# A change to a kernel

A Trainium2 kernel in Tile. Each change is traced through the code before it is run; then its result is given, and at the end why.

## The inputs

From the reference program:

~~~python
D_MODEL = 2048
BATCH = 1
SEQ = 512
DEPTH = 1
N_MIXERS = 4
PLE_DIM = 256
EPS = 1e-6
BLOCK = 128
SWA_HEADS = 32
SWA_KV_HEADS = 4
SWA_HEAD_DIM = 64
SWA_GROUP = SWA_HEADS // SWA_KV_HEADS
SWA_WIDTH = SWA_HEADS * SWA_HEAD_DIM
SWA_KV_WIDTH = SWA_KV_HEADS * SWA_HEAD_DIM
WINDOW = 128
REL_BUCKETS = 32
REL_MAX_DIST = 128
CONV_WIDTH = D_MODEL
CONV_TAPS = 3
SSM_WIDTH = D_MODEL
SSM_GROUP = 16
SSM_STATE = 64
SSM_GROUPS = SSM_WIDTH // SSM_GROUP
DT_MIN = 1e-3
DT_MAX = 1e-1
FOX_HEADS = 32
FOX_HEAD_DIM = 64
FOX_WIDTH = FOX_HEADS * FOX_HEAD_DIM
kernel_name = 'hybrid_swa_conv_s5_fox_trunk'
~~~

The reference program's inputs, by name, type and shape:

~~~text
x: float32 [1, 512, 2048]
p: float32 [1, 1, 512, 256]
norm_g: float32 [1, 2048]
final_g: float32 [2048]
rel_bias: float32 [32, 32]
swa_w_in: float32 [1, 2048, 4608]
swa_w_out: float32 [1, 2048, 2048]
swa_sinks: float32 [1, 32]
conv_w_in: float32 [0, 2048, 8192]
conv_kernel: float32 [0, 3, 2048]
conv_w_out: float32 [0, 2048, 2048]
ssm_w_in: float32 [0, 2048, 4096]
ssm_lam_re: float32 [0, 128, 64]
ssm_lam_im: float32 [0, 128, 64]
ssm_log_dt: float32 [0, 128]
ssm_b_re: float32 [0, 128, 64, 16]
ssm_b_im: float32 [0, 128, 64, 16]
ssm_c_re: float32 [0, 128, 16, 64]
ssm_c_im: float32 [0, 128, 16, 64]
ssm_d: float32 [0, 2048]
ssm_w_glu: float32 [0, 2048, 4096]
ssm_b_glu: float32 [0, 4096]
ssm_w_out: float32 [0, 2048, 2048]
fox_w_in: float32 [0, 2048, 8192]
fox_w_fg: float32 [0, 2048, 32]
fox_b_fg: float32 [0, 32]
fox_w_out: float32 [0, 2048, 2048]
ple_proj: float32 [1, 256, 2048]
ple_norm: float32 [1, 2048]
ple_gate: float32 [1, 2048, 2048]
~~~

## The kernel

This version passes the check below. Parts that the changes do not touch are left out, as marked.

~~~python
from contextlib import ExitStack
from functools import partial as partial_of
import numpy as np
import concourse.bass as bass
import concourse.tile as tile
from concourse import mybir
from concourse.masks import make_identity
from concourse._compat import with_exitstack
F32 = mybir.dt.float32
F32R = mybir.dt.float32r
AF = mybir.ActivationFunctionType
ALU = mybir.AluOpType
AX = mybir.AxisListType
PSUM = bass.MemoryType.PSUM
D = 2048
S = 512
P = 128
KC = D // P
NB = S // P
HEADS = 32
KVH = 4
HD = 64
PAIRS = HEADS // 2
TWOS = PAIRS // 2
HB = P // 2
UNITS = S // HB
QB = P // 4
KEYS = P + QB
BUCKETS = 32
MAX_DIST = 128
WINDOW = 128
PLE = 256
EPS = 1e-6
MASKED = -3.0e38
TOEP = 384
WARM = 24
XW = S + 1 + 768
def bucket_of(dist):
    exact = BUCKETS // 2
    d = np.maximum(dist, 1).astype(np.float32)
    large = exact + (
        np.log(d / exact) / np.log(MAX_DIST / exact) * (BUCKETS - exact)
    ).astype(np.int32)
    large = np.minimum(large, BUCKETS - 1)
    return np.where(dist < exact, dist, large).astype(np.int32)
@with_exitstack
def trunk_kernel(ctx: ExitStack, tc: tile.TileContext, a: dict):
    nc = tc.nc
    def pool(name, bufs=1, **kw):
        return ctx.enter_context(tc.tile_pool(name=name, bufs=bufs, **kw))
# ... lines 51 to 54 left out
    others = {"s": banks_s.enter_context(tc.tile_pool(name="psum_s", bufs=2, space=PSUM))}
    pn = const.tile([P, KC], F32, name="pn")
# ... lines 57 to 60 left out
    more = mid.enter_context(tc.tile_pool(name="more", bufs=KC // 2))
    def quarter(name):
        return whole.tile([P, 4, S], F32, tag="quarter", name=name)
    def bank(name, tag):
        return others.get(tag, psum).tile([P, 512], F32, tag=tag, name=name)
    WE = 1024
    class Weights:
        def __init__(self, ahead):
            self.srcs, self.ahead, self.raw, self.made = [], ahead, [], []
            self.todo, self.asked, self.apart = [], 0, False
        def add(self, src):
            self.srcs.append(src)
        def load(self, upto):
            for i in range(len(self.raw), upto):
                self.raw.append(wpool.tile([P, WE], F32, tag="wraw", name=f"wraw{i}"))
                nc.sync.dma_start(self.raw[i], self.srcs[i])
        def _make(self, i):
            self.load(min(i + 2, len(self.srcs)))
            raw = self.raw[i]
            hi = wpool.tile([P, WE], F32R, tag="whi", name=f"whi{i}")
            lo = wpool.tile([P, WE], F32R, tag="wlo", name=f"wlo{i}")
            nc.scalar.copy(hi, raw)
            nc.vector.tensor_sub(lo, raw, hi.bitcast(F32))
            self.made.append(tuple(t.rearrange("p (k c) -> p k c", k=8) for t in (hi, lo)))
        def get(self, i):
            while self.asked <= min(i + self.ahead, len(self.srcs) - 1):
                self.todo.append(partial_of(self._make, self.asked))
                self.asked += 1
            while self.todo and not (self.apart and i < len(self.made)):
                self.todo.pop(0)()
            return self.made[i]
    W = Weights(ahead=2)
    def mm3(ps, sh, sl, mh, ml, first, last, more=False):
        nc.tensor.matmul(ps, sh, mh, start=first, stop=False, skip_group_check=more)
        nc.tensor.matmul(ps, sh, ml, start=False, stop=False, skip_group_check=more)
        nc.tensor.matmul(ps, sl, mh, start=False, stop=last, skip_group_check=more)
    sinkb = const.tile([P, TWOS], F32, name="sinkb")
    ident = const.tile([P, P], F32, name="ident")
    make_identity(nc, ident)
    warm = const.tile([P, 1], F32, tag="one", name="warm")
    nc.vector.memset(warm, 1.0)
    nc.scalar.activation(warm, warm, AF.Sqrt)
    ones = nc.const_aps.tensor(1.0, [P, P], mybir.dt.bfloat16)
    warm_ps = bank("warm_ps", "o")
    for _ in range(WARM):
        nc.tensor.matmul(warm_ps[:, :P], ones, ones, start=True, stop=True)
    xh, xl = [], []
    q_ps = {t: bank(f"qps{t}", "p") for t in range(2)}
    blank = quarter("blank")[:, 0, : P // 2]
    nc.vector.memset(blank, 0.0)
    zeros = blank.bitcast(mybir.dt.bfloat16)
    row_of_ones = nc.const_aps.tensor(1.0, [P, S], mybir.dt.bfloat16)
    for t in range(2):
        nc.tensor.matmul(q_ps[t], zeros, row_of_ones, start=True, stop=False, skip_group_check=True)
    kt_ps = [bank(f"ktps{t}", "s") for t in range(2)]
    v_ps = [bank(f"vps{t}", "ttoo"[t]) for t in range(NB)]
    rstd1 = const.tile([P, NB], F32, name="rstd1")
    ssq1 = const.tile([P, NB], F32, tag="sums", name="ssq1")
    def run(gen):
        for _ in gen:
            pass
    def rsqrt_mean(out, ssq, n, nm):
        w = out.shape[-1]
        of = nm if w == 1 else "r"
        ms, rt, y, t = (
            const.tile([P, 1 if w == 1 else NB], F32, tag=f"{v}_{of}", name=f"{v}_{nm}")[:, :w]
# ... lines 127 to 129 left out
        nc.scalar.activation(rt, ms, AF.Sqrt)
        yield
        nc.vector.reciprocal(y, rt)
        nc.vector.tensor_mul(t, y, y)
        nc.vector.tensor_mul(t, t, ms)
        nc.vector.tensor_scalar(t, t, -0.5, 1.5, op0=ALU.mult, op1=ALU.add)
        nc.vector.tensor_mul(out, y, t)
    q_at = {int(0.5 + 3.516 * (c // 2)) - 3 + c % 2: c for c in range(2, PAIRS)}
    kinds, g = [], 0
    for m in range(2 * PAIRS - 2):
        if m in q_at:
            kinds.append(("q", q_at[m]))
        else:
            kinds.append(("g", g))
# ... lines 144 to 147 left out
    kvq = mid.enter_context(tc.tile_pool(name="kvq", bufs=1))
    rb = kvq.tile([P, S], F32, name="rb")
    pre = ExitStack()
    start_pool = pre.enter_context(tc.tile_pool(name="start", bufs=3))
    front = ExitStack()
    for k in range(KC):
# ... lines 154 to 159 left out
        both = start_pool.tile([P, 2 * 768], F32R, tag="w0s", name=f"w0s{k}")
        high_at, low_at = {512: 0, 0: 256, 256: 512}, {256: 768, 0: 1024, 512: 1280}
        def part_of(at, c, n=256):
            return both[:, at[c] : at[c] + n]
        def two_of(at):
            return both[:, min(at[0], at[256]) : max(at[0], at[256]) + 256].rearrange("p (n c) -> p n c", n=2)
        half = S // 2
        xw = start_pool.tile([P, XW], F32, tag="xw", name=f"xw{k}")
        parts = {0: (0, 2 * half + 1, XW), 1: (0, 3 * half + 1, XW)}.get(k, (0, XW))
        for c0, c1 in zip(parts, parts[1:]):
            nc.sync.dma_start(xw[:, c0:c1], a["first"][k][:, c0:c1])
        xr = xw[:, : 2 * (2 * half + 1)].rearrange("p (n c) -> p n c", n=2)[:, :, :half]
        g1 = xw[:, half : half + 1]
        w_at = {512: half + 1, 0: 3 * half + 1, 256: 4 * half + 1}
        room = acts if k < KC // 2 else more
        h = room.tile([P, S], F32R, tag="ah", name=f"xh{k}")
        l = room.tile([P, S], F32R, tag="al", name=f"xl{k}")
        h2, l2 = (v.rearrange("p (n c) -> p n c", n=2) for v in (h, l))
        def high(n=slice(0, 2)):
            nc.scalar.mul(h2[:, n], xr[:, n], g1)
        def low(n=slice(0, 2)):
            nc.vector.scalar_tensor_tensor(
                out=l2[:, n], in0=xr[:, n], scalar=g1, in1=h2[:, n].bitcast(F32), op0=ALU.mult, op1=ALU.subtract
            )
        def weights(c, n, cast):
            src = xw[:, w_at[c] : w_at[c] + n]
            to, rest = part_of(high_at, c, n), part_of(low_at, c) if n == 256 else two_of(low_at)[:, ::-1]
            cast(to, src)
            if n > 256:
                src, to = src.rearrange("p (n c) -> p n c", n=2), two_of(high_at)
            nc.vector.tensor_sub(rest, src, to.bitcast(F32))
# ... lines 191 to 238 left out
        if 3 <= k < 3 + NB:
            t = k - 3
            xn = quarter(f"xn{t}").rearrange("p k t -> p (k t)")
            nc.sync.dma_start(xn, a["x"][t * P : (t + 1) * P, :])
            nc.scalar.activation(xn, xn, AF.Square, accum_out=ssq1[:, t : t + 1])
        if k == 9:
            run(rsqrt_mean(rstd1, ssq1, D, "r1"))
            rdram = tc.dram_tile([NB, P], F32, name="rdram")
            nc.gpsimd.dma_start(rdram.rearrange("t p -> p t"), rstd1)
            nc.gpsimd.dma_start(rb, rdram.rearrange("t p -> (t p)").partition_broadcast(P))
        if k == 10:
            for h in range(4):
                nc.sync.dma_start(sinkb[QB * h : QB * h + QB], a["sinks"][h].partition_broadcast(QB))
            nc.sync.dma_start(pn, a["ple_norm"])
    W.load(3)
    W.get(0)
    Q = {}
    def evac_q(c, ps, to=None):
        to = ps if to is None else to
        d, u = divmod(c, 2)
        if u == 0:
            Q[d] = kvq.tile([P, S // QB, 4, QB], F32R, tag="q", name=f"q{d}", bufs=2)
        halves = slice(0, 64), slice(64, 128)
        def scaled():
            nc.vector.scalar_tensor_tensor(out=to, in0=ps, scalar=HD ** -0.5, in1=rb, op0=ALU.mult, op1=ALU.mult)
        def split(low):
            for e in range(2):
                src = to[halves[e]].rearrange("p (s q) -> p s q", q=QB)
                hi, lo = Q[d][halves[e], :, 2 * u + e], Q[d][halves[1 - e], :, 2 * u + e]
                if low:
                    nc.vector.tensor_sub(lo, src, hi.bitcast(F32))
                else:
                    nc.scalar.copy(hi, src)
        return scaled, partial_of(split, False), partial_of(split, True)
    during = ExitStack()
# ... lines 274 to 276 left out
        )
    )
    misc = quarter("misc")
    first_q = [evac_q(c, q_ps[c], misc[:, 3 * c]) for c in range(2)]
    for part in (first_q[0][0], first_q[1][0], *first_q[0][1:], *first_q[1][1:]):
        part()
    kt = [kvq.tile([P, S], F32, name=f"kt{t}") for t in range(2)]
    K = {}
    def make_key(h):
        t, e = divmod(h, 2)
        k = K[h] = kvq.tile([P, S // QB, 2, QB], F32R, tag="k", name=f"k{h}", bufs=2)
        same = slice(64 * e, 64 * e + 64)
        def part(low):
            src = kt[t][same].rearrange("p (j k) -> p j k", k=QB)
            for o in (slice(0, 64), slice(64, 128)):
                if low:
                    nc.vector.tensor_sub(k[o, :, 1], src, k[same, :, 0].bitcast(F32))
                else:
                    nc.scalar.copy(k[o, :, 0], src)
        return partial_of(part, False), partial_of(part, True)
    heads = lambda v: v.rearrange("p (h d) -> p h d", h=KVH)
    V = [kvq.tile([P, KVH, 2, HD], F32R, name=f"V{t}") for t in range(NB)]
    def split(dst, v):
        return (
            lambda: nc.scalar.copy(dst[:, :, 0, :], heads(v)),
            lambda: nc.vector.tensor_sub(dst[:, :, 1, :], heads(v), dst[:, :, 0, :].bitcast(F32)),
        )
    nc.vector.tensor_mul(kt[0], kt_ps[0], rb)
    for part in make_key(0):
        part()
    nc.vector.tensor_mul(kt[1], kt_ps[1], rb)
    full = quarter("values").rearrange("p k (t c) -> p (k t) c", t=2)
    values = [full[:, t] for t in range(NB)]
# ... lines 310 to 331 left out
    spsum = mid.enter_context(tc.tile_pool(name="psum_w", bufs=1, space=PSUM))
    operands = mid.enter_context(tc.tile_pool(name="operands", bufs=1, reuse_waits="tile"))
    apool = mid.enter_context(tc.tile_pool(name="attn", bufs=1, reuse_waits="tile"))
    U, T, PT, O, gates, biases = {}, {}, {}, {}, {}, {}
    DV = operands.tile([P, NB - 1, 2, KVH * 2 * HD], F32R, name="DV")
    twice = operands.tile([P, KVH * 2 * HD], F32R, name="twice")
    def spread_first():
        src = V[0][:HB].rearrange("p h l d -> p (h l d)").bitcast(F32)
        for o in range(2):
            nc.sync.dma_start(twice[HB * o : HB * o + HB].bitcast(F32), src)
    diffs = {}
    def make_diff(n):
        if n == 1:
            diffs["all"] = quarter("diffs").rearrange("p k t -> p (k t)")
        w = KVH * HD
        v = values[0] if n == 3 else diffs["all"][:, 3 * S + (n - 1) * w : 3 * S + n * w]
        lower, upper = slice(0, HB), slice(HB, P)
        nc.gpsimd.tensor_sub(v[lower], values[n][lower], values[n - 1][lower])
        nc.gpsimd.tensor_sub(v[upper], values[n - 1][upper], values[n][upper])
        dst = diffs["all"][:, (n - 1) * S : n * S].bitcast(F32R)
        diffs[n] = split(dst.rearrange("p (h l d) -> p h l d", h=KVH, l=2), v)
    def spread_diff(n):
        src = diffs["all"][:, (n - 1) * S : n * S]
        for b in range(2):
            for o in range(2):
                nc.sync.dma_start(DV[HB * o : HB * o + HB, n - 1, b].bitcast(F32), src[HB * b : HB * b + HB])
    def first_chores(i, step):
        if step == 0 and i < NB - 1:
            make_diff(i + 1)
        if step == 0 and i == 1:
            spread_first()
        if step and 1 <= i < NB:
            diffs[i][step - 1]()
        if step == 2 and 1 <= i - 1 < NB:
            spread_diff(i - 1)
        if step and 1 <= i - 2 < NB:
            split(V[i - 2], values[i - 2])[step - 1]()
    def load_bias(d):
        biases[d] = apool.tile([P, KEYS], F32, tag="bias", name=f"bias{d}", bufs=2)
        for h in range(4):
            src = bass.AP(
                tensor=tdram.tensor, offset=tdram.offset + (4 * d + h) * TOEP + P - QB, ap=[[1, QB], [1, KEYS]]
            )
            nc.sync.dma_start(biases[d][QB * h : QB * h + QB], src)
    def scores(i):
        d, g = divmod(i, UNITS)
        if g == 4 and d + 1 < TWOS:
            load_bias(d + 1)
        of_keys = K[d // 2].rearrange("p j l k -> p (j l k)")
        s_ps = spsum.tile([P, 2, S], F32, tag="w", name=f"s{i}")
        number = [min(2 * g + u + 1, 5) * QB for u in range(2)]
        for u in range(2):
            first, n = max(2 * g + u - 4, 0), number[u]
            st = Q[d][:, 2 * g + u].rearrange("p h q -> p (h q)")
            nc.tensor.matmul(s_ps[:, u, : 2 * n], st, of_keys[:, first * 2 * QB : (first * QB + n) * 2], start=True, stop=True)
        W = KEYS + 2
        t = apool.tile([P, 2, W], F32, tag="t", name=f"t{i}", bufs=3)
        at = t[:, 0, 0:1]
        def two(of, stride, n):
            return bass.AP(tensor=at.tensor, offset=at.offset + of, ap=[at.ap[0], [stride, 2], [1, n]])
        def by_block(out, u, n):
            of = s_ps[:, u, : 2 * n].rearrange("p (j l k) -> p l j k", l=2, k=QB)
            return out.rearrange("p (j k) -> p j k", k=QB), of[:, 0], of[:, 1]
        late = QB if g >= 2 else 0
        seen = [t[:, 0, 0 : P + 1], t[:, 1, 1 + late : P + 2 + late] if late else t[:, 1, 0 : P + 1]]
        near = P if g else HB
        if g == 0:
            seen = [v[:, : near + 1] for v in seen]
        both = two(0, W + 1 + late if late else W, near + 1)
        pr = [t[:, u, 1 + late * u : 1 + late * u + near] for u in range(2)]
        nc.gpsimd.tensor_copy(two(0, W + W - 1 if late else W, 1), sinkb[:, d : d + 1].unsqueeze(1).to_broadcast([P, 2, 1]))
        for u, n in enumerate(number):
            if n < near:
                nc.gpsimd.memset(t[:, u, 1 + n : 1 + near], MASKED)
        yield
        bias = biases[d][:, ::-1]
        if g < 2:
            for u, n in enumerate(number):
                blocks_of, high, low = by_block(t[:, u, 1 : 1 + n], u, n)
                nc.vector.tensor_add(blocks_of, high, bias[:, KEYS - n :].rearrange("p (j k) -> p j k", k=QB))
            for u, n in enumerate(number):
                blocks_of, high, low = by_block(t[:, u, 1 : 1 + n], u, n)
                nc.vector.tensor_add(blocks_of, low, blocks_of)
        else:
            x = t[:, :, 1 : 1 + KEYS].rearrange("p u (j k) -> p u j k", k=QB)
            of = s_ps[:, :, : 2 * KEYS].rearrange("p u (j l k) -> p u l j k", l=2, k=QB)
            spread = bias.rearrange("p (j k) -> p j k", k=QB).unsqueeze(1).to_broadcast([P, 2, KEYS // QB, QB])
            nc.vector.tensor_add(x, of[:, :, 0], spread)
            nc.vector.tensor_add(x, of[:, :, 1], x)
            nc.vector.tensor_max(two(1, W + P, QB), t[:, :, 1 : 1 + QB], t[:, :, 1 + P : 1 + KEYS])
        sm = apool.tile([P, 24], F32, tag="sm", name=f"sm{i}", bufs=4)
        nc.vector.tensor_reduce(sm[:, 0:2], both, axis=AX.X, op=ALU.max, negate=True)
        yield
        for u in range(2):
            su = seen[u]
            nc.scalar.activation(su, su, AF.Exp, bias=sm[:, u : u + 1], accum_out=sm[:, 2 + u : 3 + u])
        yield
        nc.vector.reciprocal(sm[:, 4:6], sm[:, 2:4])
        yield
        T[i] = operands.tile([P, 2, P], F32, tag="pr", name=f"pr{i}", bufs=3)
        for u in range(2):
            out, src = T[i][:, u], pr[u]
            if g == 0:
                out = T[i][:, 0, u * HB : (u + 1) * HB]
            if late and (g + u) % 2:
                out = out.rearrange("p (h k) -> p h k", h=2)[:, ::-1]
                src = src.rearrange("p (h k) -> p h k", h=2)
            nc.scalar.mul(out, src, sm[:, 4 + u : 5 + u])
    def turn(i):
        d, g = divmod(i, UNITS)
        pr = T.pop(i)
        pt = bank(f"pt{i}", "t")[:, :256]
        for u in range(2 if g else 1):
            nc.tensor.transpose(pt[:, u * P : (u + 1) * P], pr[:, u, :], ident)
        r = operands.tile([P, 2, 256], F32R, tag="r", name=f"r{i}", bufs=2)
        rh, rl = (r[:, l].rearrange("p (h u q) -> p u h q", h=4, u=2) for l in range(2))
        src = pt.rearrange("p (u h q) -> p u h q", u=2, h=4)
        if g == 0:
            lower, upper = slice(0, HB), slice(HB, P)
            nc.scalar.copy(rh[lower, 0], src[lower, 0])
            nc.scalar.copy(rl[upper, 1], src[upper, 0])
            nc.vector.tensor_sub(rh[upper, 0], src[lower, 0], rh[lower, 0].bitcast(F32))
            nc.vector.tensor_sub(rh[upper, 1], src[upper, 0], rl[upper, 1].bitcast(F32))
            nc.scalar.copy(rh[lower, 1], rl[upper, 1].bitcast(F32))
        else:
            nc.scalar.copy(rh, src)
            nc.vector.tensor_sub(rl, src, rh.bitcast(F32))
        yield
        own = None
        if g >= 2:
            own = operands.tile([P, 2, 256], F32R, tag="own", name=f"own{i}", bufs=2)
            rows = slice(0, P) if g % 2 else slice(0, HB)
            flat = lambda v: v[rows].rearrange("p l (u q) -> p (l u) q", q=HB)
            sign = -1 if g % 2 else 1
            nc.gpsimd.affine_select(
                out=flat(own), in_=flat(r).bitcast(F32), pattern=[[0, 8], [sign, HB]], compare_op=ALU.is_ge, fill=0.0,
                base=-HB - 1 if g % 2 else 0, channel_multiplier=-sign,
            )
        PT[i] = (r, own)
        yield
        if own is not None:
            here, there = slice(HB, P), slice(0, HB)
            if g % 2 == 0:
                here, there = there, here
            nc.scalar.copy(own[there, 0], own[here, 1].bitcast(F32))
    def weigh(i):
        d, g = divmod(i, UNITS)
        n, b = divmod(g, 2)
        kv = d // 2
        r, own = PT.pop(i)
        if g == 0:
            U[d] = apool.tile([P, 2, S], F32, tag="u", name=f"u{d}", bufs=3)
        if b == 0:
            O[d] = bank(f"o{i}", "o").rearrange("p (b u e q) -> p b u e q", b=2, u=2, e=2)
        ops = O[d]
        out = ops[:, b].rearrange("p u e q -> p (u e q)")
        first = V[0 if n == 0 else n - 1 + b][:, kv]
        if g == 0:
            nc.tensor.matmul(out, twice[:, kv * 2 * HD : (kv + 1) * 2 * HD], r[:, 0], start=True, stop=True)
        for low in range(2 if g else 0):
            nc.tensor.matmul(out, first, r[:, low], start=low == 0, stop=own is None and low == 1)
        if own is not None:
            nc.tensor.matmul(
                out, DV[:, n - 1, b, kv * 2 * HD : (kv + 1) * 2 * HD], own[:, 0], start=False, stop=True
            )
        yield
        if b:
            dst = U[d][:, :, n * P : (n + 1) * P].rearrange("p u (b q) -> p b u q", b=2)
            lower, upper = slice(0, 64), slice(64, 128)
            tmp = [apool.tile([P, 2, 2, HB], F32, tag=f"tmp{e}", name=f"tmp{e}_{i}", bufs=1) for e in range(2)]
            for e, (o, x) in enumerate(((lower, upper), (upper, lower))):
                nc.scalar.copy(tmp[e][o], ops[x, :, :, e, :])
            for e, o in enumerate((lower, upper)):
                nc.vector.tensor_add(dst[o], ops[o, :, :, e, :], tmp[e][o])
        if g == UNITS - 1:
            for c in (2 * d, 2 * d + 1):
                weighed.add(c)
                if c in open_gates:
                    idle.append(partial_of(gate_value, c))
    weighed, open_gates = set(), set()
    chores, idle = [], []
    def gate_value(c):
        src = gates[c // 4][:, c % 4, :]
        nc.vector.scalar_tensor_tensor(
            out=src, in0=src, scalar=0.5, in1=U[c // 2][:, c % 2], op0=ALU.mult, op1=ALU.mult
        )
    def open_gate(c, ps):
        x = gates[c // 4][:, c % 4, :]
        def opened():
            nc.vector.scalar_tensor_tensor(out=x, in0=ps, scalar=1.0, in1=x, op0=ALU.add, op1=ALU.mult)
            open_gates.add(c)
            if c in weighed:
                idle.append(partial_of(gate_value, c))
        return (
            lambda: nc.vector.tensor_mul(x, ps, rb),
            lambda: nc.scalar.activation(ps, x, AF.Tanh, scale=0.5),
            opened,
        )
    def blk(t):
        return slice(t * P, (t + 1) * P)
    rooms = []
    ORDER_OUT = ORDER_PLE = (1, 7, 6, 5, 3, 4)
    SMALL = {
# ... lines 535 to 544 left out
    def block(nm, r, c, jj, m):
        r = r if nm == "w_out" else 3 - r
        return a[nm][2 * (c - 1) + jj, 4 * (r - 1) + m]
    SUMS = [("w_out", 7), ("w_out", 5), ("w_out", 6), ("w_out", 4), ("ple_gate", 7), ("ple_gate", 5)]
    BASE = {7: (1, 2), 5: (1, 1), 6: 7, 4: 6}
    MORE = {7: (2, 2), 5: (1, 2), 6: (1, 1), 4: (2, 1)}
    def small_block(nm, r, c, m):
        return block(nm, 2, 1, c - 1, 2 * (r - 1) + m)
    def sum_small(nm, q):
        for m in range(2):
            t = summed["small", nm, q, m] = tc.dram_tile([P, WE], F32, name=f"small_{nm}_{q}_{m}")
            copies.append((t, small_block(nm, *BASE[q], m) if q in (7, 5) else summed["small", nm, BASE[q], m]))
            adds.append((t, small_block(nm, *MORE[q], m)))
# ... lines 558 to 568 left out
    SUM_STEPS = 2 * len(copies) + 6
    SUMS_EARLY = 16
    def sum_weights(i):
        if i % 2 == 0 and i // 2 < len(copies):
            nc.sync.dma_start(*copies[i // 2])
        elif i % 2 == 1 and 0 <= i // 2 - 3 < len(adds):
            nc.gpsimd.dma_start(*adds[i // 2 - 3], accum_op=ALU.add, max_dma_last_dim=8192)
    class Pieces:
        def __init__(self):
            self.specs, self.base, self.made, self.grown, self.due = [], {}, {}, {}, []
        def add(self, kind, srcs, key=None):
            self.specs.append((kind, srcs, key))
        def _prepare(self, i):
# ... lines 582 to 588 left out
            else:
                if kind == "seed":
                    t = self.grown[key] = rooms[0].tile([P, WE], F32, tag="grown", name=f"grown{i}", bufs=8)
                else:
                    self.raws += 1
                    if far_from <= i < far_to:
                        t = rooms[0].tile([P, WE], F32, tag="grown", name=f"braw{i}", bufs=8)
                    elif rooms and i >= far_to and self.raws % 4 == 0:
                        t = rooms[0].tile([P, WE], F32, tag="fourth", name=f"braw{i}")
                    else:
                        t = wpool.tile([P, WE], F32, tag="wraw", name=f"braw{i}")
                nc.sync.dma_start(t, src)
            self.base[i] = t
        def _split(self, i):
            raw = self.base.pop(i)
            hi = wpool.tile([P, WE], F32R, tag="whi", name=f"bhi{i}")
            lo = wpool.tile([P, WE], F32R, tag="wlo", name=f"blo{i}")
            n = raw.shape[-1]
            nc.scalar.copy(hi[:, :n], raw)
            nc.vector.tensor_sub(lo[:, :n], raw, hi[:, :n].bitcast(F32))
            self.made[i] = tuple([t[:, :512], t[:, 512:]] for t in (hi, lo))
        def split_last(self, k, hi, lo):
            i = len(self.specs) - 8 + k
            raw = self.base.pop(i)
            nc.scalar.copy(hi, raw)
            nc.vector.tensor_sub(lo, raw, hi.bitcast(F32))
            self.made[i] = tuple([t[:, :512], t[:, 512:]] for t in (hi, lo))
        done = raws = 0
        def ahead(self, i):
            last = len(self.specs) - 9
            for n in range(max(i, 0), min(i + 6, last) + 1):
                kind = self.specs[n][0]
                if n not in self.base and n >= self.done and kind not in ("grow", "again", "emb") and (kind == "seed" or n <= i + (5 if far_from <= n < far_to else 4 if i >= far_to else 3)):
                    self._prepare(n)
            first = at_ple[ORDER_PLE[0], 0][0] - 4
            if first <= i < first + 4 and seeds[i - first] not in self.base:
                self._prepare(seeds[i - first])
            while self.done <= min(i + 2, last):
                self._split(self.done)
                self.done += 1
        def get(self, i):
            self.ahead(i)
            key = self.specs[i][2]
            if key is not None:
                n = next((n for n in range(i + 1, len(self.specs)) if self.specs[n][2] == key), None)
                if n is not None:
                    self.due.append((i + (2 if self.specs[i][0] == "seed" else 3), n))
                    self.due.sort()
            while self.due and self.due[0][0] <= i:
                self._prepare(self.due.pop(0)[1])
            return self.made.pop(i)
    B = Pieces()
    def add_stage(nm, order):
        at = {}
# ... lines 643 to 667 left out
    EMBEDS = {
        (6, 1): [(1, 1)], (5, 0): [(5, 0)], (5, 1): [(5, 1)], (3, 0): [(3, 0)], (3, 1): [(3, 1)],
    }
    EMBED_AT = [
# ... lines 672 to 677 left out
    class Forms:
        def __init__(self, quarters, nm):
            self.q, self.nm, self.made = quarters, nm, {}
        def steps(self, p):
            self.made[p] = []
            for h in range(2):
# ... lines 684 to 693 left out
                for n in range(2):
                    v = src[:, 2 * n : 2 * n + 2]
                    fh = acts.tile([P, 2, 256], F32R, tag="ah", name=f"fh{self.nm}{p}_{h}{n}")
                    fl = acts.tile([P, 2, 256], F32R, tag="al", name=f"fl{self.nm}{p}_{h}{n}")
# ... lines 698 to 709 left out
    def projections():
        parts = {}
        for m, (kind, c) in enumerate(kinds):
            while any(v in chores for v in parts.get(m - 2, ())):
                chores.pop(0)()
            ps = bank(f"{kind}ps{c}", "p")
            for k in range(KC):
                if m == len(kinds) - 1 and k % 8 == 0:
                    B.ahead(k // 8 - 2)
                if m == len(kinds) - 1 and 2 <= k:
                    next(first_form, None)
                wh, wl = W.get(2 * m + k // 8)
                mm3(ps, wh[:, k % 8, :], wl[:, k % 8, :], xh[k], xl[k], k == 0, k == KC - 1)
                if k == KC - 1:
                    if kind == "g" and c % 4 == 0:
                        gates[c // 4] = quarter(f"gate{c // 4}")
                    parts[m] = (evac_q if kind == "q" else open_gate)(c, ps)
                    chores.extend(parts[m])
                yield
    proj = projections()
    load_bias(0)
    W.apart = True
    for n in range(KC):
        next(proj)
        if n % 4 == 3 and W.todo:
            W.todo.pop(0)()
    blocks = TWOS * UNITS
    def sums_in(i):
        if i == 0:
            return range(0, SUMS_EARLY, 2)
        if i < 4:
            return range(4 * i + 3, min(4 * i + 7, SUMS_EARLY), 2)
        n, of = SUM_STEPS - SUMS_EARLY, blocks - 4
        return range(SUMS_EARLY + (i - 4) * n // of, SUMS_EARLY + (i - 3) * n // of)
    left = KC * (len(kinds) - 1)
    def some(of, n=1):
        for _ in range(min(n, len(of))):
            of.pop(0)()
    softmax = iter(())
    for i in range(blocks + 3):
        before, softmax = softmax, scores(i) if i < blocks else iter(())
        turned = turn(i - 2) if 2 <= i < blocks + 2 else iter(())
        value = weigh(i - 3) if 3 <= i else iter(())
        next(turned, None)
        next(value, None)
        next(softmax, None)
        next(turned, None)
        next(before, None)
        next(softmax, None)
        first_chores(i, 0)
        if i in (6, 20, 36):
            idle.extend(make_key(1 + i // 16))
        todo = left // (blocks + 2 - i) if i < blocks + 2 else 0
        left -= todo
        for n in range(max(todo, 6)):
            if n < todo:
                next(proj)
            if n == 0:
                first_chores(i, 1)
                some(W.todo)
                some(chores or idle)
            elif n == 2:
                next(turned, None)
                next(value, None)
                if len(chores) > 1:
                    some(chores)
            elif n == 3:
                next(softmax, None)
            elif n == 4:
                first_chores(i, 2)
                some(chores or idle)
            elif n == 5:
                next(softmax, None)
        if i < blocks:
            for n in sums_in(i):
                sum_weights(n)
    for _ in proj:
# ... lines 787 to 794 left out
    x1s = late.tile([P, 4, NB, 512], F32, name="x1s")
    x1 = [x1s[:, j] for j in range(4)]
    ssq2 = const.tile([P, NB, 4], F32, name="ssq2")
    ssq3 = const.tile([P, NB, 5], F32, name="ssq3")
    chain = {}
    def banks(p, jj, nm):
        if p in (6, 5, 3):
            return chain[jj]
        tag = "sp"[jj] if p != 7 else "to"[jj] if nm == "o" else "t"
        ps = [bank(f"{nm}{p}_{jj}_{tb}", tag) for tb in range(2)]
        if p == 1:
            chain[jj] = ps
        return ps
    later = []
    def some_later(parts):
        for _ in range(-(-len(later) // parts)):
            later.pop(0)()
    def unit(p, jj, at, forms, todo, between=lambda m, ps: None):
        ps = banks(p, jj, forms.nm)
        f = forms.made[p]
# ... lines 815 to 826 left out
    def load_x(j, queue):
        queue.dma_start(x1[j], a["x"].rearrange("(t p) d -> p t d", p=P)[:, :, j * 512 : (j + 1) * 512])
    def partial(nm):
        return late.tile([P, 2, 2, 512], F32, tag="partial", name=nm, bufs=3)
# ... lines 831 to 834 left out
    ROOT_AT = (6, 0, 2), (6, 1, 0)
    def squares(t, j):
        nc.scalar.activation(s2[:, 1, t % 2], x1[j][:, t, :], AF.Square, accum_out=ssq2[:, t, j : j + 1])
    hT, swapped = {}, {}
    def turn(kp, th, tag):
        g = kp // 2
        if g not in hT:
            hT[g] = swapped[(g + 2) % 4] = quarter(f"hT{g}")
        tp = bank(f"tp{kp}_{th}", tag)
        for n in range(2):
            k = 2 * kp + n
            for tb in range(2):
                src = x1[k // 4][:, 2 * th + tb, (k % 4) * P : (k % 4 + 1) * P]
                nc.tensor.transpose(tp[:, (2 * n + tb) * P : (2 * n + tb + 1) * P], src, ident)
        for n in range(2):
            k = 2 * kp + n
            nc.scalar.mul(hT[g][:, k % 4, th * 256 : th * 256 + 256], tp[:, n * 256 : n * 256 + 256], pn[:, k : k + 1])
    SQ = P // 4
    apart, gathered = {}, {}
    def turn_blocks(j, th):
# ... lines 855 to 857 left out
        else:
            t = late.tile([P, WE], F32, tag="e", name=f"blocks{j}_{th}", bufs=2)
        to = t.rearrange("p (a k t q) -> p t k a q", a=4, k=4, t=2)
# ... lines 861 to 866 left out
    def gather_blocks(j, th):
        src = apart[j, th].rearrange("(b i) (a x) -> a i b x", b=4, a=4)
        room = s1[:, j % 2] if not th else s7[:, 0 if j == 1 else j % 2] if j != 0 else s2[:, 0]
        to = gathered[j, th] = room.rearrange("p n c -> p (n c)")
        for quad in range(4):
            nc.gpsimd.dma_start(to[SQ * quad : SQ * quad + SQ].rearrange("p (b x) -> p b x", b=4), src[quad])
    def scale_turned(j, th):
        if j not in hT:
            hT[j] = swapped[(j + 2) % 4] = quarter(f"hT{j}")
        src = gathered[j, th].rearrange("p (b k t q) -> p k b t q", b=4, k=4, t=2)
        for n in range(4):
            to = hT[j][:, n, th * 256 : th * 256 + 256].rearrange("p (t b q) -> p b t q", t=2, b=4)
            nc.scalar.mul(to, src[:, n], pn[:, 4 * j + n : 4 * j + n + 1])
# ... lines 880 to 889 left out
    def turns_due(at):
        for part, j, th in turns_at.get(at, ()):
            part(j, th)
# ... lines 893 to 897 left out
    def add_to_x(j, t, sign, ps):
        xt = x1[j][:, t, :]
        if sign > 0:
            nc.vector.tensor_add(xt, ps, xt)
        else:
            nc.vector.tensor_sub(xt, xt, ps)
        missing[j, t] -= 1
        if not missing[j, t]:
            if j >= 2 and t >= 2:
                squares(t, j)
            else:
                squares_due.append(partial_of(squares, t, j))
    class Small:
        def __init__(self, nm, quarters, at, add_up, tags, due):
            self.due = due
            self.nm, self.q, self.at, self.add_up, self.tags = nm, quarters, at, add_up, tags
            self.sums, self.forms, self.made, self.ps, self.done = None, {}, {}, {}, {}
        def form(self, q):
            if self.sums is None:
                at = late.tile([P, WE], F32, tag={"o": "fourth", "g": "spare"}[self.nm], name=f"small_sums_{self.nm}")
# ... lines 918 to 926 left out
            fh, fl = (
                acts.tile([P, 2, 256], F32R, tag=tag, name=f"small_{tag}{self.nm}{q}").rearrange(
# ... lines 929 to 945 left out
        def prepare(self, q):
            next(self.made.setdefault(q, self.form(q)))
# ... lines 948 to 975 left out
    class Embedding:
        def __init__(self, at):
            self.at, self.done = at, 0
            flat = lambda v: v.rearrange("p a b c -> p (a b c)")
            v1, v7 = flat(s1), flat(s7)
            self.b1, self.b4, self.b5 = v7[:, :512], v7[:, 512:WE], v7[:, WE:]
            self.b2, self.b3 = v1[:, :WE], v1[:, WE:]
            self.p = s2[:, 0]
            self.forms, self.X, self.temp = {}, {}, {}
            self.next = 0
        def src(self, r, c, jj):
            return a["ple_proj"][(r - 1) * P : r * P, (2 * (c - 1) + jj) * 512 : (2 * (c - 1) + jj + 1) * 512]
        def left(self):
            self.left_of = late.tile([P, 2, 512], F32, tag="spare", name="left_of")
# ... lines 990 to 1026 left out
        def make_forms(self):
            r = self.p
            high, low = (late.tile([P, WE], F32R, tag="e", name=f"p_{v}", bufs=2) for v in ("high", "low"))
            rest = late.tile([P, D], F32R, tag="fg", name="p_rest")
# ... lines 1031 to 1039 left out
            def split(q, v):
                fh, fl = at[q]
                nc.scalar.copy(fh, v)
                nc.vector.tensor_sub(fl, v, fh.bitcast(F32))
# ... lines 1044 to 1055 left out
        def times(self, q, piece, half, banks, first=False):
            fh, fl = self.forms[q]
            (bh, bl) = (v[half] for v in piece)
            for tb in range(2):
                mm3(banks[tb], fh[:, blk(tb)], fl[:, blk(tb)], bh, bl, first, True, True)
        def bank_pair(self, name, tag):
            return [bank(f"{name}{self.done}_{tb}", tag) for tb in range(2)]
        def room(self, c):
            return late.tile([P, 2, 512], F32, tag="grown", name=f"made{c}_{self.done}", bufs=8)
        def keep(self, c, jj, fill, to=None):
            to = self.room(c) if to is None else to
            for tb in range(2):
                fill(to[:, tb], tb)
            nc.gpsimd.dma_start(embeds[c, jj], to)
# ... lines 1070 to 1113 left out
    def add_y(p, jj, tb, ps):
        c11, c12, c21, c22 = ((2 * v + jj, 2 * u + tb) for u in range(2) for v in range(2))
        whither = {
            1: [(c11, -1)], 7: [(c22, 1), (c21, -1)], 6: [(c21, -1)], 5: [(c22, 1)], 3: [(c12, 1)],
            4: [(c21, 1)],
        }[p]
        for (j, t), sign in whither:
            add_to_x(j, t, sign, ps)
# ... lines 1122 to 1126 left out
    waiting = {(7, 0): (1, 0), (6, 0): (1, 1)}
    held = {}
    fg = None
    last_out = ExitStack()
    for n, p in enumerate(ORDER_OUT):
# ... lines 1132 to 1138 left out
        for jj in range(2):
            later.extend(held.pop(waiting.get((p, jj)), ()))
            calls = iter(range(4))
            def between(m, ps):
                if (p, jj, m) in EMBED_AT:
                    embedding.slot()
                q = small_steps.get((p, jj, m))
                if q is not None:
                    small_out.prepare(q)
                for q in SMALL["w_out"].get((p, jj), {}).get(m, ()):
                    small_out.product(q)
            def todo():
                step = next(calls)
                part = x_at.get((p, jj, step))
# ... lines 1153 to 1187 left out
    power = const.tile([P, NB], F32, name="power")
    nc.gpsimd.memset(power, -0.5)
    def power_of_mean(out, ssq, nm):
        w = out.shape[-1]
        ms = const.tile([P, NB], F32, tag="ms_r", name=f"ms_{nm}")[:, :w]
        nc.vector.tensor_scalar(ms, ssq, 1.0 / D, EPS, op0=ALU.mult, op1=ALU.add)
        yield
        nc.gpsimd.tensor_tensor(out, ms, power[:, :w], op=ALU.pow)
    rstd2 = const.tile([P, NB], F32, name="rstd2")
    ss2 = const.tile([P, NB], F32, tag="sums", name="ss2")
    done = {t: 0 for t in range(NB)}
    embed_of = {}
    def load_embeds(c, jj):
        t = embed_of[c, jj] = late.tile([P, 2, 512], F32, tag="e", name=f"e{c}_{jj}", bufs=2)
        nc.sync.dma_start(t, embeds[c, jj])
    def embeds_for(of, which):
        return {t: embed_of[of, which][:, t % 2] for t in ((2, 3) if of == 5 else (0, 1))}
# ... lines 1205 to 1232 left out
    def gain(j):
        return fg[:, j * 512 : (j + 1) * 512]
    def by_gain(t, j):
        nc.vector.tensor_mul(x1[j][:, t, :], x1[j][:, t, :], gain(j))
    def store(t, j):
        nc.sync.dma_start(a["out"][t * P : (t + 1) * P, j * 512 : (j + 1) * 512], x1[j][:, t, :])
    def row(t, j, yn):
        xt = x1[j][:, t, :]
        nc.vector.scalar_tensor_tensor(out=xt, in0=xt, scalar=yn, in1=gain(j), op0=ALU.mult, op1=ALU.mult)
# ... lines 1242 to 1259 left out
    def gate_later(*v):
        zs = gate(*v)
        steps = [[partial_of(next, z, None) for z in zs] for _ in range(4 if v[0] == "sum" else 3)]
        if v[0] in (5, 3, "sum"):
            moved.append(steps.pop())
        if v[0] == "sum":
            moves.extend(steps.pop())
        if v[:2] == (5, 0):
            steps.insert(0, [lambda: None])
        later[:0] = [step for of in steps for step in of]
# ... lines 1270 to 1272 left out
    lower, upper = slice(0, 288), slice(288, 512)
    opened = {}
    def open_bank(jj, tb, tag, c=slice(0, 512)):
        ps = opened[jj, tb, c.start] = bank(f"open{jj}_{tb}_{c.start}", tag)
        nc.scalar.mul(ps[:, c], s2[:, jj, tb, c], -1.0)
# ... lines 1278 to 1280 left out
    def split_last(k):
        if k % 2 == 0:
            rooms4[k // 2] = quarter(f"last{k}").rearrange("p k t -> p (k t)").bitcast(F32R)
        tag = {"tag": "grown", "bufs": 8} if k else {"tag": "spare"}
        lo = late.tile([P, WE], F32R, name=f"low{k}", **tag)
        B.split_last(k, rooms4[k // 2][:, k % 2 * WE : (k % 2 + 1) * WE], lo)
    def add_small(j, t, sign, ps):
        v = s1[:, j, t]
        (nc.vector.tensor_add if sign > 0 else nc.vector.tensor_sub)(v, *((ps, v) if sign > 0 else (v, ps)))
# ... lines 1290 to 1295 left out
    for n, p in enumerate(ORDER_PLE[:-1]):
# ... lines 1297 to 1304 left out
        for jj in range(2):
            calls = iter(range(4))
            def todo():
# ... lines 1308 to 1321 left out
                if (p, jj, step) == (3, 1, 0):
                    fg = late.tile([P, D], F32, tag="fg", name="fg")
# ... lines 1324 to 1350 left out
            def between(m, ps):
                if (p, m) == (7, 3):
                    gate(p, jj, ps, None)
                q = ple_steps.get((p, jj, m))
                if q is not None:
                    small_ple.prepare(q)
                for q in SMALL["ple_gate"].get((p, jj), {}).get(m, ()):
                    small_ple.product(q)
                if (p, jj, m) == (6, 1, 1):
                    later.append(partial_of(gate_later, "sum", 0, None, embeds_for(1, 0)))
# ... lines 1361 to 1377 left out
    def block(jj, tb, c=slice(0, 512), share=1.0):
        ps = opened[jj, tb, c.start]
        for k in range(8):
            fh, fl = f[k // 2]
            bh, bl = B.made[at_ple[4, jj][k // 2]]
            mm3(
                ps[:, c], fh[:, k % 2, blk(tb)], fl[:, k % 2, blk(tb)], bh[k % 2][:, c], bl[k % 2][:, c],
                False, k == 7, True,
            )
        return gated(2 + tb, jj, ps[:, c], s2[:, jj, tb, c], embed_of[4, jj][:, tb], c, share)
# ... lines 1388 to 1390 left out
    for _ in range(2):
# ... lines 1392 to 1396 left out
    yn2 = const.tile([P, 3], F32, name="yn2")
    ssum = const.tile([P, 3], F32, name="ssum")
    nc.gpsimd.memset(power[:, 3:], 0.5)
    def rows_by_gain(t):
        for j in (2, 3):
            row(t, j, yn2[:, t : t + 1])
            store(t, j)
    def rows_by_root(t, js):
        for j in js:
            nc.scalar.mul(x1[j][:, t, :], x1[j][:, t, :], yn2[:, t : t + 1])
            store(t, j)
# ... lines 1408 to 1447 left out
    base, yn = (const.tile([P, 1], F32, name=f"{v}_3") for v in ("base", "yn"))
# ... lines 1449 to 1464 left out
    def scaled(x):
        nc.vector.tensor_scalar_mul(x, x, yn)
    xs = [x1[j][:, 3, :] for j in range(4)]
    def scaled_by_gain(x, c):
        nc.vector.scalar_tensor_tensor(out=x, in0=x, scalar=yn, in1=gain(1)[:, c], op0=ALU.mult, op1=ALU.mult)
# ... lines 1470 to 1482 left out
    tiles = lambda v: f(v.reshape(KC, P, -1, P).transpose(2, 1, 0, 3).reshape(-1, P, KC * P))
# ... lines 1484 to 1511 left out
def kernel(**inputs):
# ... lines 1513 to 1516 left out
    for name, v in laid_out(inputs).items():
        arrays[f"in_{name}"] = v
        aps[name] = nc.dram_tensor(f"in_{name}", v.shape, mybir.dt.from_np(v.dtype), kind="ExternalInput").ap()
    aps["out"] = nc.dram_tensor("out_0", (S, D), F32, kind="ExternalOutput").ap()
# ... lines 1521 to 1525 left out
~~~

## The check

Each version is built for the chip and then run in the instruction-level simulator with its race detector on. The run must end, and the outputs must be finite and agree with the reference within bounds. A version can fail by a data race, a semaphore race, a deadlock, NaN or inf, wrong values, a read of memory that it has not written, or a refusal by the build. The simulator fills memory that was never written with NaN and refuses most reads of bytes that still belong to an earlier tile. Tile gives a tile its slot at its first write; tiles of one tag take their slots in the order in which the code first writes them, while other ready work may be reordered; a deadlock over slots is found when the kernel is built.

## Change 1, to the kernel above

~~~diff
--- before.py
+++ after.py
@@ -134,7 +134,7 @@
         nc.vector.tensor_mul(t, t, ms)
         nc.vector.tensor_scalar(t, t, -0.5, 1.5, op0=ALU.mult, op1=ALU.add)
         nc.vector.tensor_mul(out, y, t)
-    q_at = {int(0.5 + 3.516 * (c // 2)) - 3 + c % 2: c for c in range(2, PAIRS)}
+    q_at = {int(0.5 + 3.333 * (c // 2)) - 3 + c % 2: c for c in range(2, PAIRS)}
     kinds, g = [], 0
     for m in range(2 * PAIRS - 2):
         if m in q_at:
@@ -280,7 +280,8 @@
     first_q = [evac_q(c, q_ps[c], misc[:, 3 * c]) for c in range(2)]
     for part in (first_q[0][0], first_q[1][0], *first_q[0][1:], *first_q[1][1:]):
         part()
-    kt = [kvq.tile([P, S], F32, name=f"kt{t}") for t in range(2)]
+    both_kt = kvq.tile([P, 2, S], F32, name="kt")
+    kt = [both_kt[:, t] for t in range(2)]
     K = {}
     def make_key(h):
         t, e = divmod(h, 2)
@@ -385,7 +386,7 @@
             st = Q[d][:, 2 * g + u].rearrange("p h q -> p (h q)")
             nc.tensor.matmul(s_ps[:, u, : 2 * n], st, of_keys[:, first * 2 * QB : (first * QB + n) * 2], start=True, stop=True)
         W = KEYS + 2
-        t = apool.tile([P, 2, W], F32, tag="t", name=f"t{i}", bufs=3)
+        t = apool.tile([P, 2, W], F32, tag="t", name=f"t{i}", bufs=2)
         at = t[:, 0, 0:1]
         def two(of, stride, n):
             return bass.AP(tensor=at.tensor, offset=at.offset + of, ap=[at.ap[0], [stride, 2], [1, n]])
@@ -428,32 +429,49 @@
         yield
         nc.vector.reciprocal(sm[:, 4:6], sm[:, 2:4])
         yield
-        T[i] = operands.tile([P, 2, P], F32, tag="pr", name=f"pr{i}", bufs=3)
         for u in range(2):
-            out, src = T[i][:, u], pr[u]
+            nc.scalar.mul(pr[u], pr[u], sm[:, 4 + u : 5 + u])
+        yield
+        a, v = divmod(i, 2)
+        if not v:
+            T[a] = operands.tile([P, 512], F32, tag="turned", name=f"turned{a}", bufs=2)
+        to = T[a].rearrange("p (j v u q) -> p v u j q", j=4, v=2, u=2)[:, v]
+        for u in range(2):
+            out, src = to[:, u], pr[u].rearrange("p (j q) -> p j q", q=QB)
             if g == 0:
-                out = T[i][:, 0, u * HB : (u + 1) * HB]
+                out = to[:, 1, 2 * u : 2 * u + 2]
             if late and (g + u) % 2:
-                out = out.rearrange("p (h k) -> p h k", h=2)[:, ::-1]
-                src = src.rearrange("p (h k) -> p h k", h=2)
-            nc.scalar.mul(out, src, sm[:, 4 + u : 5 + u])
+                out, src = (w.rearrange("p (x y) q -> p x y q", x=2) for w in (out, src))
+                out = out[:, ::-1]
+            nc.vector.transpose(out, src)
+    apart_of, back = {}, {}
+    def within(v, a):
+        return v[:, :, QB if a % (UNITS // 2) == 0 else 0 :]
+    def send(a):
+        apart_of[a] = tc.dram_tile([P, 512], F32, name=f"turned_of{a}")
+        nc.sync.dma_start(*(within(v.rearrange("p (j x) -> p j x", j=4), a) for v in (apart_of[a], T.pop(a))))
+    def fetch(a):
+        back[a] = operands.tile([P, 512], F32, tag="back", name=f"back{a}", bufs=2)
+        src = apart_of.pop(a).rearrange("(h k) (j x) -> j k h x", h=4, j=4)
+        for j in range(4):
+            to = back[a][QB * j : QB * j + QB].rearrange("p (h x) -> p h x", h=4)
+            nc.sync.dma_start(within(to, a), within(src[j], a))
     def turn(i):
-        d, g = divmod(i, UNITS)
-        pr = T.pop(i)
-        pt = bank(f"pt{i}", "t")[:, :256]
-        for u in range(2 if g else 1):
-            nc.tensor.transpose(pt[:, u * P : (u + 1) * P], pr[:, u, :], ident)
+        g = i % UNITS
+        a, v = divmod(i, 2)
+        src = back[a].rearrange("p (h v x) -> p v h x", h=4, v=2)[:, v]
         r = operands.tile([P, 2, 256], F32R, tag="r", name=f"r{i}", bufs=2)
-        rh, rl = (r[:, l].rearrange("p (h u q) -> p u h q", h=4, u=2) for l in range(2))
-        src = pt.rearrange("p (u h q) -> p u h q", u=2, h=4)
         if g == 0:
+            rh, rl = (r[:, l].rearrange("p (h u q) -> p u h q", h=4, u=2) for l in range(2))
+            src = src[:, :, QB:]
             lower, upper = slice(0, HB), slice(HB, P)
-            nc.scalar.copy(rh[lower, 0], src[lower, 0])
-            nc.scalar.copy(rl[upper, 1], src[upper, 0])
-            nc.vector.tensor_sub(rh[upper, 0], src[lower, 0], rh[lower, 0].bitcast(F32))
-            nc.vector.tensor_sub(rh[upper, 1], src[upper, 0], rl[upper, 1].bitcast(F32))
+            nc.scalar.copy(rh[lower, 0], src[lower])
+            nc.scalar.copy(rl[upper, 1], src[upper])
+            nc.vector.tensor_sub(rh[upper, 0], src[lower], rh[lower, 0].bitcast(F32))
+            nc.vector.tensor_sub(rh[upper, 1], src[upper], rl[upper, 1].bitcast(F32))
             nc.scalar.copy(rh[lower, 1], rl[upper, 1].bitcast(F32))
         else:
+            rh, rl = (r[:, l].rearrange("p (h x) -> p h x", h=4) for l in range(2))
             nc.scalar.copy(rh, src)
             nc.vector.tensor_sub(rl, src, rh.bitcast(F32))
         yield
@@ -480,7 +498,7 @@
         kv = d // 2
         r, own = PT.pop(i)
         if g == 0:
-            U[d] = apool.tile([P, 2, S], F32, tag="u", name=f"u{d}", bufs=3)
+            U[d] = both_kt if d == 6 else apool.tile([P, 2, S], F32, tag="u", name=f"u{d}", bufs=2)
         if b == 0:
             O[d] = bank(f"o{i}", "o").rearrange("p (b u e q) -> p b u e q", b=2, u=2, e=2)
         ops = O[d]
@@ -498,11 +516,11 @@
         if b:
             dst = U[d][:, :, n * P : (n + 1) * P].rearrange("p u (b q) -> p b u q", b=2)
             lower, upper = slice(0, 64), slice(64, 128)
-            tmp = [apool.tile([P, 2, 2, HB], F32, tag=f"tmp{e}", name=f"tmp{e}_{i}", bufs=1) for e in range(2)]
+            tmp = apool.tile([P, 2, 2, HB], F32, tag="tmp", name=f"tmp_{i}", bufs=1)
             for e, (o, x) in enumerate(((lower, upper), (upper, lower))):
-                nc.scalar.copy(tmp[e][o], ops[x, :, :, e, :])
+                nc.scalar.copy(tmp[o], ops[x, :, :, e, :])
             for e, o in enumerate((lower, upper)):
-                nc.vector.tensor_add(dst[o], ops[o, :, :, e, :], tmp[e][o])
+                nc.vector.tensor_add(dst[o], ops[o, :, :, e, :], tmp[o])
         if g == UNITS - 1:
             for c in (2 * d, 2 * d + 1):
                 weighed.add(c)
@@ -746,10 +764,10 @@
         for _ in range(min(n, len(of))):
             of.pop(0)()
     softmax = iter(())
-    for i in range(blocks + 3):
+    for i in range(blocks + 7):
         before, softmax = softmax, scores(i) if i < blocks else iter(())
-        turned = turn(i - 2) if 2 <= i < blocks + 2 else iter(())
-        value = weigh(i - 3) if 3 <= i else iter(())
+        turned = turn(i - 6) if 6 <= i < blocks + 6 else iter(())
+        value = weigh(i - 7) if 7 <= i else iter(())
         next(turned, None)
         next(value, None)
         next(softmax, None)
@@ -759,15 +777,21 @@
         first_chores(i, 0)
         if i in (6, 20, 36):
             idle.extend(make_key(1 + i // 16))
-        todo = left // (blocks + 2 - i) if i < blocks + 2 else 0
+        todo = left // (blocks + 6 - i) if i < blocks + 6 else 0
         left -= todo
         for n in range(max(todo, 6)):
             if n < todo:
                 next(proj)
+            if n == 4 and i % 2 == 0 and 2 <= i <= blocks:
+                send(i // 2 - 1)
+            if n == 2 and i % 2 == 0 and 4 <= i <= blocks + 2:
+                fetch(i // 2 - 2)
             if n == 0:
                 first_chores(i, 1)
                 some(W.todo)
                 some(chores or idle)
+            elif n == 1:
+                next(before, None)
             elif n == 2:
                 next(turned, None)
                 next(value, None)
~~~

### Trace

1. The hunks, in order.
 - `q_at`: 3.516 becomes 3.333. This moves q among the 30 entries of `kinds`, and so the birth of the `Q` (bufs=2) and `gates` tiles.
 - `kt`: two [P,S] tiles become views of `both_kt` [P,2,S].
 - Tag "t": bufs 3 to 2.
 - End of `scores`: tag "pr" goes. Scaling is in place, then a yield, then `nc.vector.transpose` into "turned" (bufs=2).
 - New `within`, `send`, `fetch`: DRAM tiles, tag "back" (bufs=2). `turn` reads `back` and no longer PSUM bank "t".
 - `U`: bufs 3 to 2, with d == 6 on `both_kt`. The two "tmp" tiles become one.
 - Main loop: blocks+7 trips, `turn(i - 6)`, `weigh(i - 7)`, todo over blocks+6, an extra `next(before)` at n == 1, and send/fetch calls.

2. Positions from 3.333: c//2 = 1..7 gives int(3.833)=3, 7, 10, 13, 17, 20, 23. Less 3, the q entries are m = 0,1, 4,5, 7,8, 10,11, 14,15, 17,18, 20,21. That is 14 distinct values below 30, so 16 g entries remain: m = 2,3,6,9,12,13,16,19,22..29. How the sources are added (lines 144-147) is left out. The printed `projections` takes c from `kinds`.

3. Loop rate: left = 16*29 = 464 over 70 trips, so trips 0..25 make 6 calls and trips 26..69 make 7 (156 + 308 = 464). Entry m completes at call 16m after the prelude, which covers m = 0.

4. Is each `Q[d]` complete before `scores(8d)`, and made after `Q[d-2]` is last read at i = 8d-9? The (first, second) completion trips are:
 - d=2: calls 64, 80, i = 10 and 13; needed at 16, Q[0] last read at 7.
 - d=3: 112, 128, i = 18 and 21; needed at 24, Q[1] last read at 15.
 - d=4: i = 26 and 28; needed at 32, Q[2] last read at 23.
 - d=5: 224, 240, i = 35 and 37; needed at 40, Q[3] last read at 31.
 - d=6: i = 42 and 44; needed at 48, Q[4] last read at 39.
 - d=7: i = 49 and 51; needed at 56, Q[5] last read at 47.

 The tightest drain is d=5: call 240 is the last of i = 37, and i = 38 pops its three parts at n = 0, 2 and 4. Both conditions hold for every d.

5. `U` with two slots: is `U[d-2]` fully read by `gate_value`, in code order, before `U[d]` is first written? The first write is in `weigh(8d+1)`, at i = 8d+8, n == 2.
 - U[2] at 24: gates 0, 1 (m=2,3) complete at i = 5 and 7, weighed at 14.
 - U[3] at 32: gate 3 (m=9, call 144) at i = 23, weighed at 22.
 - U[4] at 40: gate 5 (m=13, call 208) at i = 33, weighed at 30.
 - U[5] at 48: gate 7 (m=19) is call 304, the first call of i = 47.

 The last one is narrow. At i = 47 the chores are empty beforehand, because m=18 finished at i = 44 and its parts went at i = 45. The parts of m=19 then pop at n = 0, n = 2 (two remain, `len(chores) > 1`) and n = 4, where `opened` appends `gate_value(7)` to `idle`. At i = 48, n = 0, `some(chores or idle)` emits it: chores are empty (m=20 completes at i = 49), and idle holds nothing older, since gate 6 went near i = 41 and the keys near 37. The U[5] write comes at n == 2 of that trip. The order holds by two steps of n.

6. U[7] writes at i = 64. U[4] needs gates 8, 9 (m=22,23; calls 352, 368; i = 53 and 56), read by about i = 58. U[6] is `both_kt`: kt's last reader is `make_key(3)`, queued at i = 36 and emitted soon after, while U[6] is first written at i = 56. It is the same tile object, so the write-after-read is tracked. `both_kt[:, t]` is [P,S] and `U[6][:, c % 2]` is [P,S], so shapes agree. Both pools belong to `mid`.

7. Generator segments of `scores(i)`: top of i, second call of i, n == 3, n == 5, then the scaling at the top of i+1 and transposes at i+1, n == 1. `range(max(todo, 6))` always reaches n == 1. Tile t[i] is last read at i+1, n == 1, and t[i+2] is first written at the top of i+2. Two slots suffice.

8. Does `send` run after both halves are written? send(0) is at i = 2, n == 4; block 1 transposes at i = 2, n == 1. send(31) is at i = 64; block 63's `before` runs at i = 64, n == 1. fetch(a) is at i = 2a+4 (a=31 at 66), and turn(2a), turn(2a+1) at 2a+6 and 2a+7 (63 at 69). `back[a+2]` is written at 2a+8 and `T[a+2]` at 2a+5, after send at 2a+2. Both two-slot tags fit. DMA into and out of the DRAM tile are ordered by tracked dependencies on the tile.

9. Values. Could the transpose leave keys in the wrong rows? The Trainium skill's VectorE page says the engine transposes 32×32 blocks independently. Partition 32h+q, column 32j+k goes to partition 32h+k, block j, column q. `T[a]` is therefore [32h+k, (j v u q)]. `fetch` reads "(h k) (j x) -> j k h x" into rows 32j+k, columns (h x). `turn` takes "p (h v x) -> p v h x", giving [P,4,64] with x = (u q), the old (h u q) layout of `r`. The old half swap (two halves of 64) is now x=2 of pairs of 32-blocks, reversed on the output: the same swap.

10. Unwritten bytes at g == 0: only `to[:, 1, 2u:2u+2]` is written, so columns 0..31 of each j group stay blank. g == 0 means v = 0 and a % 4 == 0, where `within` starts at QB = 32 in both DMAs, and `turn` takes `src[:, :, QB:]`. Rows 0..63 hold u = 0 and rows 64..127 u = 1, as before. Every byte read was written.

11. Legality: the transpose runs SBUF to SBUF in F32, with at most three free dims on out. The output's innermost run is 32. No PSUM or GpSimd access is added. In `scores` and `turn` the name `a` becomes local, and neither body uses the input dict. `T.pop(a)` in the argument generator runs once, as the source.

12. "tmp": e = 0 writes the lower partitions, e = 1 the upper, and each add reads its own half. Disjoint.

13. Space per partition: minus 3072 (pr), plus 8192 (turned, back), minus 1296 (t), minus 4096 (U), minus 1024 (tmp). The sum is -1296 bytes before padding, so the footprint falls.

14. Quarters: gate 0 is now first written at i = 5, after `diffs`, instead of at i = 0. Previously values, diffs and gate 0 were already live together, so at least three slots exist. The slot of `misc` is finished by then. `r` and `own` keep a distance of one trip between `turn` and `weigh`. The final drain (lines 787-794) is left out. As before, the last projection ends one trip before the last weigh (i = 69 and 70).

15. No fault was found. The riskiest new access is the first write of U[5] into two slots at i = 48, closed by `some(chores or idle)` at n == 0 of the same trip. The transposes with strided and reversed outputs come next, resting on the block rule. The forecast is a pass, with residual risk in the operand rules of the transpose.

Verdict before the run: it passes the check (chance of passing: 82 in 100).

### Result

The version passed the check.

## Why change 1 passed

A near version deadlocked:

~~~text
DeadlockException: Deadlock detected!
Tile u6_4306 (needed by I-4399, InstTensorTensor from kernel.py::522) is waiting for a slot of tag 'u' of pool 'attn' (bufs=2); all of that tag's slots are held by u4_3277, u5_3789.
Tile back27_4520 (needed by I-4521, InstDMACopy from kernel.py::457) is waiting for a slot of tag 'back' of pool 'operands' (bufs=2); all of that tag's slots are held by back25_4272, back26_4390.
If the tiles on a line above must be live at the same time, raise bufs= for their tag or give some of them another tag.
  line 1544, in kernel: with tile.TileContext(nc) as tc, tc.manual_schedule(engines={mybir.EngineType.PE}):
~~~

From that version to this one:

~~~diff
--- before.py
+++ after.py
@@ -281,5 +281,6 @@
     for part in (first_q[0][0], first_q[1][0], *first_q[0][1:], *first_q[1][1:]):
         part()
-    kt = [kvq.tile([P, S], F32, name=f"kt{t}") for t in range(2)]
+    both_kt = kvq.tile([P, 2, S], F32, name="kt")
+    kt = [both_kt[:, t] for t in range(2)]
     K = {}
     def make_key(h):
@@ -498,5 +499,5 @@
         r, own = PT.pop(i)
         if g == 0:
-            U[d] = apool.tile([P, 2, S], F32, tag="u", name=f"u{d}", bufs=2)
+            U[d] = both_kt if d == 6 else apool.tile([P, 2, S], F32, tag="u", name=f"u{d}", bufs=2)
         if b == 0:
             O[d] = bank(f"o{i}", "o").rearrange("p (b u e q) -> p b u e q", b=2, u=2, e=2)
~~~

The tightest place is tag "u" at `bufs=2`. `weigh(49)`, the first write of `U[6]`, falls at i = 56, n == 2. `U[4]` is still needed there: gate 9 is entry m = 23, call 368, and 156 + 7·30 = 366 calls precede trip 56, so it completes at n == 1 of that trip. `next(value, None)` runs before `some(chores)`, so `gate_value(9)` is coded later, about i = 57, n == 4.

The line `U[d] = both_kt if d == 6 else ...` takes `U[6]` off the tag. kt's last reader, `make_key(3)`, was queued at i = 36. `U[7]` then takes a slot at i = 64, after `U[4]` is read.

Without that line the near version stopped: `u6_4306` waits for "u", held by `u4_3277` and `u5_3789`. `back27_4520`, held up by `back25` and `back26`, is likely the pile-up behind it. The message does not name the pending reader of `u4`; `gate_value(9)` is likely. Nor does it show why that reader could not be scheduled past the wait.

The deciding rule, from the code and message: when all of a tag's slots are held, one must be released before the tag's next first write can go. The old kernel had three slots and weighed four trips earlier; that version passed.

The trace in hindsight. Steps 5 and 6 decided it. Step 6 places the write of `U[6]` at i = 56 and gates 8 and 9 at i = 53 and 56, and sees that `both_kt` takes `U[6]` off the tag; it does not say that two slots alone would deadlock. Its "about i = 58" recounts to i = 57, n == 4. The gate numbers used in steps 5 and 6 (`g` is counted in lines 144-147) and step 14's final drain rest on left-out lines, and step 14's slot count of "quarter" is inferred. The pass settles for the checker the transpose's strided and reversed outputs, the quarter slots and the narrow `U[5]` order at i = 48; it settles nothing about a chip.

To carry over. When a change delays consumers and cuts a tag's `bufs`, compute for each reuse the trip and sub-step of the next first write against the last read of the slot's old tile; for a tile that fails, a further slot or storage outside the tag is one cure.
